# A change to a kernel

A Trainium2 kernel in raw Bass. Each change is traced through the code before it is run; then its result is given, and at the end why.

## The inputs

From the reference program:

~~~python
D_MODEL = 1024
BATCH = 1
SEQ = 512
DEPTH = 2
N_A = DEPTH // 2
N_B = DEPTH - N_A
N_HEADS = 16
HEAD_DIM = D_MODEL // N_HEADS
CONV_W = 3
D_FF = 2816
Q_BLOCK = 128
EPS = 1e-6
DEPTH_2 = 1
GLA_HEADS = 4
GLA_DK = D_MODEL // 2 // GLA_HEADS
GLA_DV = D_MODEL // GLA_HEADS
GLA_QK_W = GLA_HEADS * GLA_DK
GLA_V_W = GLA_HEADS * GLA_DV
GLA_GATE_RANK = 16
GLA_GATE_NORMALIZER = 16.0
GLA_LOG_GATE_MIN = -0.5
GLA_CHUNK = 64
SWA_HEADS = 8
SWA_KV_HEADS = 2
SWA_HEAD_DIM = 128
SWA_Q_W = SWA_HEADS * SWA_HEAD_DIM
SWA_KV_W = SWA_KV_HEADS * SWA_HEAD_DIM
SWA_WINDOW = 128
SWA_BLOCK = 128
ROPE_THETA = 10000.0
D_FF_2 = -(-8 * D_MODEL // (3 * 256)) * 256
NORM_EPS = 1e-6
IN_SPLITS = (GLA_QK_W, GLA_QK_W, GLA_V_W, GLA_V_W, GLA_GATE_RANK, GLA_GATE_RANK,
             SWA_Q_W, SWA_KV_W, SWA_KV_W, D_MODEL, D_MODEL)
D_IN = sum(IN_SPLITS)
_drawn_inputs = setup_inputs
def setup_inputs(seed=0):
    out = dict(first_inputs(seed))
    for name, value in second_inputs(seed + 1).items():
        if name != "x":
            out[name + "_2"] = value
    return out
def setup_inputs(seed=0):
    import zlib
    import numpy as np
    out = dict(_drawn_inputs(seed))
    spreads = {}
    factors = {'attn_norm': 2.751,
     'ffn_norm': 4.208,
     'kv_norm': 8.0,
     'k_norm': 8.0,
     'q_norm': 8.0,
     'norm_mix_g_2': 4.615,
     'gla_gate_bias_fwd_2': 8.0,
     'gla_gate_up_bwd_2': 2.685,
     'gla_gate_bias_bwd_2': 64.0,
     'gla_out_norm_g_2': 27.096,
     'swa_q_norm_g_2': 23.423,
     'swa_k_norm_g_2': 23.124,
     'swa_sinks_2': 8.0,
     'norm_ffn_g_2': 16.435}
    for name, (base, spread) in spreads.items():
        noise = np.random.default_rng([zlib.crc32(name.encode()), seed]).standard_normal(out[name].shape)
        drawn = base * np.exp(spread * noise) if base else spread * noise
        out[name] = __import__('jax').numpy.asarray(drawn.astype(out[name].dtype))
    for name, factor in factors.items():
        out[name] = (out[name] * factor).astype(out[name].dtype)
    return out
~~~

## The kernel

This version passes the check below. Parts that the changes do not touch are left out, as marked.

~~~python
from contextlib import ExitStack
import numpy as np
import concourse.bass as bass
from concourse import mybir
F32 = mybir.dt.float32
F32R = mybir.dt.float32r
BF16 = mybir.dt.bfloat16
ACT = mybir.ActivationFunctionType
ALU = mybir.AluOpType
AX = mybir.AxisListType
P = 128
S = 512
D = 1024
KT = D // P
TB = S // P
FF = 2816
FT = FF // P
EPS = 1e-6
# ... lines 19 to 22 left out
GH = 4
GDK = 128
CH = 64
NCH = S // CH
GATE_RANK = 16
SWA_GROUPS = 2
SWA_Q = 4
G_Q, G_K, G_V, G_R, G_LR = 0, 512, 1024, 2048, 3072
S_Q, S_K, S_V, GA, GB = 3104, 4128, 4384, 4640, 5664
(R_ATTN, R_FFN, R_KV, R_MIX, R_FFN2, R_ACONV, R_GBF, R_GBB, R_OUTG, R_SQG, R_SKG, R_QN, R_KN,
 R_BF) = (0, 16, 32, 40, 48, 56, 80, 84, 88, 90, 91, 92, 93, 94)
N_PRM = 96
# ... lines 35 to 38 left out
class WeightPhase:
# ... lines 40 to 50 left out
    def unit(self, i, j):
        return i * self.U + (self.base + j)
# ... lines 53 to 61 left out
class Steps:
    def __init__(self, engine, sem):
        self.engine, self.sem = engine, sem
# ... lines 65 to 80 left out
    def link(self, ins):
        self.n += 1
        ins.then_inc(self.sem, 1)
        self.engine.wait_ge(self.sem, self.value())
def loop(engine, iters, body, steps=None, start=0):
# ... lines 86 to 99 left out
def build(nc, T, out, stop=99):
    with ExitStack() as ctx:
        sems = {}
        def sem(name):
            if name not in sems:
                sems[name] = ctx.enter_context(nc.semaphore(name))
            return sems[name]
        pos = [(nc.sbuf_base + 31) // 32 * 32]
        def at(name, shape, dt, offset=None):
            size = int(np.prod(shape[1:])) * (2 if dt == BF16 else 4)
            if offset is None:
                offset = pos[0]
                pos[0] += (size + 31) // 32 * 32
            return nc.alloc_sbuf_tensor_at(name, shape, dt, offset=offset)
        XT = at("XT", [P, KT, S], F32)
        XH = at("XH", [P, KT, S], F32R)
        XL = at("XL", [P, KT, S], F32R)
        raw_at, RAW = [], []
# ... lines 118 to 120 left out
        ring_at = []
        WH, WL = [], []
# ... lines 123 to 127 left out
        W = []
# ... lines 129 to 131 left out
        IDF = at("IDF", [P, P], F32)
        ONE = at("ONE", [P, P], F32)
        ONE64 = at("ONE64", [P, P], F32)
        IDB = at("IDB", [P, P], BF16)
        MCAUSAL = at("MCAUSAL", [P, P], BF16)
        MUPPER = at("MUPPER", [P, P], BF16)
        PRM = at("PRM", [P, N_PRM], F32)
        FC = at("FC", [P, 2 * N_FC], F32)
        SINK = at("SINK", [P, 8], F32)
        COL = at("COL", [P, 40], F32)
        EPSC, ONEC, TICK = COL[:, 0:1], COL[:, 1:2], COL[:, 2:3]
        NEGM, RS, RINV = COL[:, 4:8], COL[:, 8:12], COL[:, 12:16]
        SNEG, SRS, SINV, SESK = [[COL[:, c + d:c + d + 4] for d in (0, 16)] for c in (4, 8, 12, 16)]
        SMAX = COL[:, 36:40]
        BIG = pos[0]
        assert BIG + 2 * FT * S * 4 <= nc.sbuf_usable_end, (BIG, nc.sbuf_usable_end)
        KB = 1024
        XIN = at("XIN", [P, TB, D], F32, BIG)
        PROW = at("PROW", [P, 3, P], F32, BIG + 16 * KB)
        CST = at("CST", [P, C_GF], F32, BIG + 18 * KB)
# ... lines 152 to 168 left out
        CT = at("CT", [P, TB, HEADS], F32, BIG + 88 * KB)
        assert BIG + 88 * KB + 4 * TB * HEADS <= nc.sbuf_usable_end
        QB = list(range(TB))[::-1]
        PROB = [PQ[:, 0:128], PQ[:, 128:384], PQ[:, 384:768], W[7][:, 0:S]]
# ... lines 173 to 184 stand in the diff
        SL = at("SL", [P, NCH - 1, 2 * P], F32R, BIG + 75 * KB)
        ST = [at(f"ST{k}", [P, 2 * P], F32, BIG + (82 + k) * KB) for k in range(2)]
        SCH = at("SCH", [P, S], F32R, BIG + 84 * KB)
        SCL = at("SCL", [P, S], F32R, BIG + 86 * KB)
        SC0 = at("SC0", [P, S], F32, BIG + 86 * KB)
        UP = at("UP", [2 * GATE_RANK, 2 * GH * GDK], F32, BIG + 68 * KB)
        GMASK = [W[9][:, 0:P], W[9][:, P:2 * P]]
        EBL = [W[9][:, 2 * P + d * NCH:2 * P + (d + 1) * NCH] for d in range(2)]
        YSH = at("YSH", [P, KT, S], F32R, BIG + 32 * KB)
        YSL = at("YSL", [P, KT, S], F32R, BIG + 48 * KB)
        SKH, SKL = [at(n, [P, S], F32R, BIG + (64 + 2 * k) * KB) for k, n in enumerate(("SKH", "SKL"))]
        SVH, SVL = [at(n, [P, TB, P], F32R, BIG + (68 + 2 * k) * KB) for k, n in enumerate(("SVH", "SVL"))]
        SQH = [at(f"SQH{t}", [P, S], F32R, BIG + (72 + 4 * t) * KB) for t in range(SWA_Q)]
        SQL = [at(f"SQL{t}", [P, S], F32R, BIG + (74 + 4 * t) * KB) for t in range(SWA_Q)]
        SROT = at("SROT", [P, S], F32, ring_at[3])
        SPH = [at("SPH0", [P, S], F32R, W_at[1]), at("SPH1", [P, S], F32R, raw_at[3])]
        SPL = [at("SPL0", [P, S], F32R, W_at[5]), at("SPL1", [P, S], F32R, raw_at[3] + 2 * KB)]
        SPROB = [[W[k][:, 0:3 * P] for k in (2, 3, 4, 6)],
                 [at(f"SPROB{t}", [P, 3 * P], F32, ring_at[3] + 2 * t * KB) for t in range(SWA_Q)]]
        MGH = at("MGH", [P, KT, S], F32R, BIG + 64 * KB)
# ... lines 205 to 210 stand in the diff
            bank = (0, 1)[n % 2] if n // 2 < 2 else (4, 5)[n % 2]
            return bank, slice(n // 2 % 2 * 2 * P, (n // 2 % 2 + 1) * 2 * P)
        PS = ctx.enter_context(nc.psum_tensor("PS", [P, 8, S], F32))
        cums = nc.dram_tensor("cums", (HEADS, S), F32, kind="Internal").ap()
# ... lines 215 to 217 left out
        def wphase(ring, iters, units):
            return WeightPhase(stream, ring, iters, units)
        def col(base, step=P):
            return lambda i: i * step + base
        a_in, a_out = rows(T["a_w_in"][0]), rows(T["a_w_out"][0])
# ... lines 223 to 225 left out
        w_in, w_og, w_os, w_out = [rows(T[n][0]) for n in ("w_in_2", "w_o_gla_2", "w_o_swa_2", "w_out_2")]
        def square_units(w, n=4):
            return [(w, 0, KT, col(j * P, n * P)) for j in range(n)]
        def ffn_phases(l):
# ... lines 230 to 235 left out
            return wphase(4, FT // 2, u), wphase(3, KT // 2, d)
        ph = {}
        ph["mix"] = wphase(3, KT, [(a_in, 0, KT, col(D)), (a_in, 0, KT, col(2 * D)), (a_in, 0, KT, col(0))])
        ph["mix_out"] = wphase(4, 2, square_units(a_out))
        if stop > 1:
            ph["up0"], ph["down0"] = ffn_phases(0)
        if stop > 2:
            ph["forget"] = wphase(4, 1, [(kvf, 0, KT, lambda i: 2 * D + HEADS - P)])
            ph["attn"] = wphase(4, PAIRS, [(kvf, 0, KT, col(0)), (kvf, 0, KT, col(D)),
                                           (qg, 0, KT, col(0)), (qg, 0, KT, col(D))])
            ph["attn_out"] = wphase(4, 2, square_units(b_out))
        if stop > 3:
# ... lines 248 to 254 stand in the diff
                               [(w_in, 0, KT, col(S_Q + t * P, SWA_Q * P)) for t in range(SWA_Q)] +
                               [(w_in, 0, KT, col(S_V))])
            ph["merge"] = wphase(2, KT, [(w_in, 0, KT, col(GA)), (w_in, 0, KT, col(GB)),
                                         (w_og, 0, KT, col(0)), (w_os, 0, KT, col(0))])
            ph["out2"] = wphase(2, 2, square_units(w_out))
            stream["owner"][2] = stream["owner"][3] = stream["units"] - 1
        if stop > 5:
            ph["up2"], ph["down2"] = ffn_phases(2)
# ... lines 263 to 266 left out
        def window_out(t, i, q):
            c = slice(q * P, (q + 1) * P)
# ... lines 269 to 277 left out
        def _(sp):
            for t in range(TB):
                sp.dma_start(XIN[:, t, :], T["x"][0, t * P:(t + 1) * P, :]).then_inc(sem("x_loaded"), 16)
# ... lines 281 to 314 left out
        def _(pe):
            def unit(p, i, j, bank, xh, xl, first=True, last=True, ready=None):
                pe.wait_ge(split_done, p.unit(i, j) + 1)
                s, (_, k0, nk, _) = p.slot(j), p.units[j]
                for k in range(nk):
                    if ready:
                        pe.wait_ge(ready[0], ready[2] + ready[1] * (k0 + k + 1))
                    o = PS[:, bank, :]
                    pe.matmul(o, WH[s][:, k, :], xh[:, k0 + k, :], start=first and k == 0, stop=False)
                    pe.matmul(o, WH[s][:, k, :], xl[:, k0 + k, :], start=False, stop=False)
                    mm = pe.matmul(o, WL[s][:, k, :], xh[:, k0 + k, :], start=False, stop=last and k == nk - 1)
                mm.then_inc(unit_done, 1)
            def product(o, ah, al, bh, bl, start=True, stop=True, loose=False):
                pe.matmul(o, ah, bh, start=start, stop=False, skip_group_check=loose)
                pe.matmul(o, ah, bl, start=False, stop=False, skip_group_check=loose)
                return pe.matmul(o, al, bh, start=False, stop=stop, skip_group_check=loose)
# ... lines 331 to 375 left out
            def turn(b, h):
                H = 2 * b + h
                pe.wait_ge(sem("prob"), H * TB + TB)
                for j in range(TB):
                    for q in range(j, TB):
                        tr = pe.transpose(PS[:, 4 + j, (q - j) * P:(q - j + 1) * P],
# ... lines 382 to 397 left out
            def attention():
# ... lines 399 to 403 left out
                for t in range(TB):
                    tr = pe.transpose(PS[:, 1, t * P:(t + 1) * P], W[4][:, t * P:(t + 1) * P], IDF[:, :])
                tr.then_inc(sem("fg_t"), 1)
                p = ph["attn"]
                def body(i):
# ... lines 409 to 438 left out
                    for t in range(TB):
                        tr = pe.transpose(PS[:, 3, t * P:(t + 1) * P], W[5][:, t * P:(t + 1) * P], IDF[:, :])
                    tr.then_inc(sem("v_t"), 1)
# ... lines 442 to 449 left out
                residual(ph["attn_out"], 2, 1, OH, OL, (sem("o_low"), 1, 0),
                         [(sem("kq_read"), 2 * PAIRS), (sem("vg_read"), 2 * PAIRS)])
            def gates():
                pe.wait_ge(sem("resid"), tiles(3) + KT)
                unit(ph["lr"], 0, 0, 0, XH, XL, ready=(sem("xld"), 1, tiles(3)))
# ... lines 455 to 494 stand in the diff
                    pe.wait_ge(sem("gd_low"), n * 3 + 2)
                    if d == 1:
# ... lines 497 to 503 stand in the diff
                        tr = pe.transpose(PS[:, 3, t * P:(t + 1) * P], W[8][:, t * P:(t + 1) * P], IDF[:, :])
                    tr.then_inc(sem("g_kt_t"), 1)
                def keys_values(d):
                    n = 2 * i + d
                    pe.wait_ge(sem("gd_low"), n * 3 + 3)
                    for c in chunk_order(d):
                        r, b = slice(c % 2 * CH, c % 2 * CH + CH), c // 2
                        bank, cols = kv_place(c)
                        product(PS[:, bank, cols], KTH[r, b * P:(b + 1) * P], KTL[r, b * P:(b + 1) * P],
                                VGH[r, b, :], VGL[r, b, :]).then_inc(sem("g_kv"), 1)
                scores(0)
                pe.wait_ge(sem("g_read"), i * 6 + 4)
                for t in range(TB):
                    for u in range(2):
                        tr = pe.transpose(PS[:, 4 + t // 2, (t % 2 * 2 + u) * P:(t % 2 * 2 + u + 1) * P],
                                          W[3 + u][:, t * P:(t + 1) * P], IDF[:, :])
                tr.then_inc(sem("gv_t"), 1)
                unit(p, i, 4, 6, XH, XL)
                pe.wait_ge(sem("gv_low"), i * 2 + 2)
                keys_values(0)
                unit(p, i, 5, 7, XH, XL)
                scores(1)
                pe.wait_ge(sem("g_read"), i * 6 + 6)
# ... lines 527 to 537 stand in the diff
                def head_sum(n):
                    pe.wait_ge(sem("sw_sq"), i * 5 + (n + 1))
                    if n >= 2:
                        pe.wait_ge(sem("sw_v"), i * 5 + (n - 1))
                    pe.matmul(PS[:, 4 + n % 2, :], ONE[:, :], E[n % 2][:, :], start=True, stop=True).then_inc(sem("sw_sum"), 1)
                for j in range(6):
                    if j == 3 and later:
                        pe.wait_ge(sem("sw_out"), i * TB)
                    unit(p, i, j, j % 4, XH, XL)
# ... lines 547 to 549 left out
                for t in range(TB):
                    tr = pe.transpose(PS[:, 6, t * P:(t + 1) * P], W[9][:, t * P:(t + 1) * P], IDF[:, :])
                tr.then_inc(sem("sv_t"), 1)
                pe.wait_ge(sem("sv_low"), i + 1)
                pe.wait_ge(sem("sw_low"), i * 5 + 5)
                def scores(q):
# ... lines 556 to 558 left out
                    for t in range(SWA_Q):
# ... lines 560 to 563 left out
                        if q > 0:
                            mm = pe.matmul(PS[:, 4 + t, 0:P], IDB[:, :], MUPPER[:, :], start=False,
                                           stop=q == TB - 1, skip_group_check=True)
                        if q < TB - 1:
                            mm = pe.matmul(PS[:, 4 + t, (len(win) - 1) * P:len(win) * P], IDB[:, :], MCAUSAL[:, :],
                                           start=False, stop=True, skip_group_check=True)
                        mm.then_inc(sem("sw_scores"), 1)
                scores(0)
                for q in range(TB):
# ... lines 573 to 576 left out
                    for jj in range(len(win)):
                        if q > 0 and jj == 0:
                            pe.wait_ge(sem("sw_plow"), i * SEEN[TB] + SEEN[q])
                        for t in range(SWA_Q):
                            tr = pe.transpose(PS[:, jj, t * P:(t + 1) * P], SPROB[q % 2][t][:, jj * P:(jj + 1) * P], IDF[:, :])
                        tr.then_inc(sem("sw_pt"), 1)
# ... lines 583 to 589 left out
            def merge(i):
                p = ph["merge"]
                for j, (xh, xl) in enumerate(((XH, XL), (XH, XL), (YGH, YGL), (YSH, YSL))):
                    if isinstance(i, int) and i == 0:
                        if j == 3:
                            pe.wait_ge(sem("sw_out"), SWA_GROUPS * TB)
# ... lines 596 to 602 left out
            for l in range(2):
                tr = pe.transpose(PS[:, 2, P * (l + 1):P * (l + 1) + P], PROW[:, 1 + l, :], CST[:, C_ID:C_ID + P])
            tr.then_inc(sem("prm_t"), 1)
            pe.wait_ge(sem("x_loaded"), 16 * TB)
            for m in range(KT):
                if m >= 2:
                    pe.wait_ge(sem("resid"), tiles("_x") + m - 1)
                for t in range(TB):
                    tr = pe.transpose(PS[:, m % 2, t * P:(t + 1) * P], XIN[:, t, m * P:(m + 1) * P], CST[:, C_ID:C_ID + P])
                tr.then_inc(sem("xt"), 1)
            p = ph["mix"]
            pe.wait_ge(sem("resid"), tiles("_x") + KT)
            def mix(i):
                for j in range(3):
                    if not isinstance(i, int) or i > 0:
                        pe.wait_ge(sem(f"mix_{'chb'[j]}"), i * 1)
                    unit(p, i, j, j, XH, XL, ready=(sem("xld"), 1, tiles("_x")) if isinstance(i, int) and i == 0 and j == 0 else None)
# ... lines 620 to 622 left out
            residual(ph["mix_out"], 0, 1, BUH, BUL, (sem("mix_low"), 1, 0),
# ... lines 624 to 628 left out
            if stop > 3:
                ffn(1, 2)
            if stop > 4:
                gates()
# ... lines 633 to 639 stand in the diff
                         [(sem("mg_read"), 4 * KT), (sem("mg_read"), 4 * KT)])
            if stop > 5:
                ffn(2, 4)
            pe.wait_ge(sem("resid"), tiles(last_resid) + KT)
            for t in range(TB):
                for h in range(2):
# ... lines 646 to 648 left out
                    for m in range(4):
                        tr = pe.transpose(PS[:, 2 + n % 2, m * P:(m + 1) * P],
                                          XT[:, 4 * h + m, t * P:(t + 1) * P], IDF[:, :])
                    tr.then_inc(sem("out_t"), 1)
        @block.scalar
        def _(act):
            steps = Steps(act, sem("act_step"))
            link = steps.link
            def rsqrt(v, r, rr, ready, value, done):
                act.wait_ge(ready, value)
                link(act.activation(r, v, ACT.Ln))
                link(act.activation(r, r, ACT.Exp, scale=-0.5))
                act.activation(rr, r, ACT.Square).then_inc(done, 1)
            def norm(n):
                rsqrt(W[4][:, 0:S], W[5][:, 0:S], W[6][:, 0:S], sem("nv"), ORDER[n] + 1, sem("nrr"))
            def residual(n, iters, tpi, gains):
                def body(i):
                    for t in range(tpi):
# ... lines 667 to 673 left out
                        act.activation(W[2 + t % 2][:, 0:S], tile(XT, m), ACT.Square).then_inc(sem("sq"), 1)
                        for xh, _, row in gains:
                            act.activation(tile(xh, m), tile(XT, m), ACT.Copy,
                                           scale=column(PRM, m + row)).then_inc(sem("xhd"), 1)
# ... lines 678 to 692 left out
            def softmax(b, h):
                H = 2 * b + h
                for k, q in enumerate(QB):
                    act.wait_ge(sem("score_max"), H * TB + (k + 1))
                    pr = PROB[q][:, 0:(q + 1) * P]
                    act.activation(pr, pr, ACT.Exp, bias=NEGM[:, q:q + 1],
                                   accum_out=RS[:, q:q + 1]).then_inc(sem("exp"), 1)
# ... lines 700 to 725 left out
            def attention():
# ... lines 727 to 738 left out
                def body(i):
# ... lines 740 to 763 left out
                    act.copy(VH[:, :, :], PS[:, 3, :].rearrange("p (t c) -> p t c", t=TB)).then_inc(sem("v_high"), 1)
# ... lines 765 to 770 left out
            def gates():
                act.wait_ge(sem("up_zeroed"), 1)
                for d, name in enumerate(("gla_gate_up_fwd_2", "gla_gate_up_bwd_2")):
                    act.dma_start(UP[d * GATE_RANK:(d + 1) * GATE_RANK, d * GH * GDK:(d + 1) * GH * GDK],
                                  T[name][0]).then_inc(sem("up_loaded"), 16)
                norm(3)
                act.dma_start(W[9][:, 0:2 * P], T["consts"][:, C_GF:C_GF + 2 * P]).then_inc(sem("g_masks"), 16)
                for t in range(2 * GH):
                    z, sp = W[2 + t % 2][:, 0:S], W[4 + t % 2][:, 0:S]
                    act.wait_ge(sem("z_read"), t + 1)
                    link(act.activation(sp, z, ACT.Abs))
# ... lines 782 to 793 stand in the diff
                    act.copy(tile(YGH, i * 2 + u), W[3 + u][:, 0:S]).then_inc(sem("g_yhigh"), 1)
            def gla(i):
                later = not isinstance(i, int) or i > 0
                def decays(d):
                    act.wait_ge(sem("prm_ready"), 3)
                    act.activation(W[7][:, 0:S], tile(BC, i + GH * d), ACT.Exp).then_inc(sem("g_e"), 1)
                    act.activation(W[8][:, 0:S], tile(BC, i + GH * d), ACT.Exp, scale=-1.0).then_inc(sem("g_e"), 1)
# ... lines 801 to 807 stand in the diff
                    act.copy(KIH[:, :], W[8][:, 0:S]).then_inc(sem("gd_high"), 1)
                def high_tail_keys(d):
                    act.wait_ge(sem("g_kt_t"), 2 * i + (d + 1))
                    act.copy(KTH[:, :], PS[:, 3, :]).then_inc(sem("gd_high"), 1)
                def high_states(d):
                    n = 2 * i + d
                    if d == 1 or later:
                        act.wait_ge(sem("g_inter"), n * 1)
                    for s in range(NCH - 1):
                        act.wait_ge(sem("g_st"), n * (NCH - 1) + (s + 1))
                        act.copy(SH[:, s, :], ST[s % 2][:, :]).then_inc(sem("g_state_high"), 1)
                if later:
                    act.wait_ge(sem("g_sc_low"), i * 1)
                else:
                    act.wait_ge(sem("g_cum"), 2 * GH)
# ... lines 823 to 830 stand in the diff
                    act.copy(VGH[:, 2 * b:2 * b + 2, :], PS[:, 4 + b, :].rearrange("p (t c) -> p t c", t=2)).then_inc(sem("gv_high"), 1)
                act.wait_ge(sem("gd_low"), i * 6 + 2)
                decays(1)
                high_qk(1)
# ... lines 835 to 837 left out
                act.copy(SCH[:, :], W[7][:, 0:S]).then_inc(sem("g_sc_high"), 1)
                for u in range(2):
                    act.wait_ge(sem("g_read"), i * 6 + (5 + u))
                    act.activation(E[u][:, :], W[5 + u][:, 0:S], ACT.Exp, scale=-1.0).then_inc(sem("g_rexp"), 1)
                high_states(1)
            def swa(i):
                if isinstance(i, int) and i == 0:
                    act.wait_ge(sem("g_ylow"), 2 * GH)
                    for k in range(2):
                        act.dma_start(W[7 + k][:, 0:S], T["consts"][:, C_COS + k * S:C_COS + (k + 1) * S]).then_inc(sem("rope"), 16)
                def square(n):
                    act.wait_ge(sem("sw_read"), i * 6 + (n + 1))
                    act.activation(E[n % 2][:, :], W[(1, 9)[n % 2]][:, 0:S], ACT.Square).then_inc(sem("sw_sq"), 1)
                def head_rsqrt(n):
                    rsqrt(W[3][:, 0:S], W[2][:, 0:S], W[4][:, 0:S], sem("sw_v"), i * 5 + (n + 1), sem("sw_rr"))
# ... lines 853 to 855 left out
                for n in range(5):
                    act.wait_ge(sem("sw_x"), i * 5 + (n + 1))
                    act.copy((SQH[n - 1] if n else SKH)[:, :], W[(1, 9)[n % 2]][:, 0:S]).then_inc(sem("sw_high"), 1)
# ... lines 859 to 863 left out
                act.copy(SVH[:, :, :], PS[:, 6, :].rearrange("p (t c) -> p t c", t=TB)).then_inc(sem("sv_high"), 1)
                later = not isinstance(i, int) or i > 0
                def exps(q):
# ... lines 867 to 871 left out
                    for t in range(SWA_Q):
# ... lines 873 to 876 left out
                        act.activation(SPROB[q % 2][t][:, 0:len(win) * P], PS[:, 4 + t, 0:len(win) * P], ACT.Exp,
                                       bias=SNEG[q % 2][:, t:t + 1], accum_out=SRS[q % 2][:, t:t + 1]).then_inc(sem("sw_exp"), 1)
# ... lines 879 to 885 left out
                for q in range(TB):
                    if q < TB - 1:
                        exps(q + 1)
                    for jj in range(len(WIN[q])):
# ... lines 890 to 893 left out
                        act.copy(SPH[k % 2][:, :], PS[:, jj, :]).then_inc(sem("sw_phigh"), 1)
# ... lines 895 to 898 left out
                    act.copy(window_out(YSH, i, q), PS[:, 3, :].rearrange("p (t c) -> p t c", t=SWA_Q)).then_inc(sem("sw_ohigh"), 1)
            def merge(i):
# ... lines 901 to 905 left out
                act.copy(tile(MGH, i), W[3][:, 0:S]).then_inc(sem("mg_high"), 1)
            act.dma_start(CST[:, :], T["consts"][:, 0:C_GF]).then_inc(sem("consts"), 16)
            act.wait_ge(sem("zeroed"), 1)
            for to, src in PARAM_DMAS(PROW, T):
                act.dma_start(to, src).then_inc(sem("params"), 16)
            if stop > 4:
              act.dma_start(SINK[:, :], T["swa_sinks_2"][0].partition_broadcast(P)).then_inc(sem("sinks"), 16)
            residual("_x", 1, KT, [(XH, XL, R_ATTN)])
            norm("_x")
            def mix(i):
                act.wait_ge(sem("mix_bu"), i + 1)
                act.wait_ge(sem("prm_ready"), 3)
                act.copy(tile(BUH, i), W[4][:, 0:S]).then_inc(sem("mix_high"), 1)
            loop(act, KT, mix, steps)
            residual(0, 2, 4, [(XH, XL, R_FFN)] if stop > 1 else [])
            if stop > 1:
                ffn(0, 0, True, [(XH, XL, R_ATTN + KT)] if stop > 2 else [])
            if stop > 2:
                attention()
                residual(2, 2, 4, [(XH, XL, R_FFN + KT)] if stop > 3 else [])
            if stop > 3:
                ffn(1, 2, True, [(XH, XL, R_MIX)] if stop > 4 else [])
            if stop > 4:
                gates()
# ... lines 930 to 936 stand in the diff
            if stop > 5:
                ffn(2, 4, False, [])
        @block.vector
        def _(dve):
            steps = Steps(dve, sem("dve_step"))
            link = steps.link
            def newton(v, r, rr, ready, value, out_, signal=None):
                dve.wait_ge(ready, value)
                link(dve.tensor_tensor(v, v, rr, ALU.mult))
                link(dve.tensor_scalar(v, v, -0.5, 1.5, ALU.mult, ALU.add))
                ins = dve.tensor_tensor(out_, r, v, ALU.mult)
                if signal is None:
                    link(ins)
                else:
                    ins.then_inc(signal, 1)
            def norm(n):
                dve.wait_ge(sem("nsum"), ORDER[n] + 1)
                dve.tensor_scalar(W[4][:, 0:S], PS[:, 7, :], 1.0 / D, EPS, ALU.mult, ALU.add).then_inc(sem("nv"), 1)
                newton(W[4][:, 0:S], W[5][:, 0:S], W[6][:, 0:S], sem("nrr"), ORDER[n] + 1, W[0][:, 0:S])
            def residual(n, iters, tpi, gains, take):
                def body(i):
                    for t in range(tpi):
# ... lines 959 to 966 left out
                        else:
                            dve.wait_ge(sem("acc"), tiles(n) + m)
                            dve.tensor_tensor(acc, acc, sq, ALU.add).then_inc(sem("acc"), 1)
                        for g, (xh, xl, row) in enumerate(gains):
                            dve.wait_ge(sem("xhd"), tiles(n) + m + 1)
                            dve.scalar_tensor_tensor(tile(xl, m), tile(XT, m), column(PRM, m + row),
                                                     tile(xh, m).bitcast(F32), ALU.mult,
                                                     ALU.subtract).then_inc(sem("xld"), 1)
                loop(dve, iters, body, steps)
            def add_products(p, groups):
                def take(i, t, m):
                    dve.wait_ge(unit_done, p.unit(i, t * groups + groups - 1) + 1)
# ... lines 979 to 1052 left out
            def attention():
# ... lines 1054 to 1064 left out
                dve.tensor_tensor_scan(W[4][:, 0:S], W[5][:, 0:S], W[3][:, 0:S], 0.0, ALU.mult, ALU.add).then_inc(sem("fg_c"), 1)
# ... lines 1066 to 1069 left out
                def read(i, j, w, name, n):
                    dve.wait_ge(unit_done, p.unit(i, j) + 1)
# ... lines 1072 to 1076 left out
                def body(i):
# ... lines 1078 to 1103 left out
                    link(dve.tensor_scalar(W[6][:, 0:S], W[6][:, 0:S], 1.0, None, ALU.add))
                    link(dve.reciprocal(W[6][:, 0:S], W[6][:, 0:S]))
                    dve.wait_ge(sem("v_high"), i + 1)
                    dve.tensor_tensor(VL[:, :, :], PS[:, 3, :].rearrange("p (t c) -> p t c", t=TB),
                                      VH[:, :, :].bitcast(F32), ALU.subtract).then_inc(sem("v_low"), 1)
                body(0)
                loop(dve, PAIRS, body, steps, start=1)
                for h in range(2):
                    softmax(PAIRS - 1, h)
                    low_probs(PAIRS - 1, h)
                    take_out(PAIRS - 1, h)
# ... lines 1115 to 1120 stand in the diff
                dve.tensor_tensor(W[1][r, 0:S], PS[r, 0, :], W[0][r, 0:S], ALU.mult).then_inc(sem("lr"), 1)
                link(dve.memset(W[7][:, 0:S], 1.0))
                link(dve.memset(W[7][:, 0:S:CH], 0.0))
                def cumulate(t):
                    z, sp, lg = W[2 + t % 2][:, 0:S], W[4 + t % 2][:, 0:S], W[6][:, 0:S]
                    dve.wait_ge(sem("z_sp"), t + 1)
                    link(dve.scalar_tensor_tensor(lg, z, 0.0, sp, ALU.min, ALU.subtract))
                    link(dve.tensor_scalar(lg, lg, 1.0 / 16.0, -0.5, ALU.mult, ALU.max))
                    o = BC[:, t, :]
                    if t >= GH:
                        lg, o = lg[:, ::-1], o[:, ::-1]
                    dve.tensor_tensor_scan(o, W[7][:, 0:S], lg, 0.0, ALU.mult, ALU.add).then_inc(sem("g_cum"), 1)
# ... lines 1133 to 1153 stand in the diff
                                      ALU.subtract).then_inc(sem("g_ylow"), 1)
            def gla(i):
                p = ph["gla"]
                later = not isinstance(i, int) or i > 0
                w7, w8 = W[7][:, 0:S], W[8][:, 0:S]
                def read(j):
                    dve.wait_ge(unit_done, p.unit(i, j) + 1)
                    bank = PS[:, (2, 4, 0, 1, 6, 7)[j], :]
                    if j == 0:
                        ins = dve.scalar_tensor_tensor(W[1][:, 0:S], bank, GDK ** -0.5, W[0][:, 0:S], ALU.mult, ALU.mult)
                    else:
                        ins = dve.tensor_tensor(W[1 + j][:, 0:S], bank, W[0][:, 0:S], ALU.mult)
                    ins.then_inc(sem("g_read"), 1)
                def decay(d):
                    n = 2 * i + d
                    dve.wait_ge(sem("g_e"), n * 2 + 2)
                    link(dve.tensor_copy(EBL[d], W[7][:, CH - 1:S:CH] if d == 0 else W[7][:, 0:S:CH]))
                    dve.wait_ge(sem("g_read"), i * 6 + 2)
# ... lines 1172 to 1178 stand in the diff
                    dve.tensor_tensor(w8.rearrange("p (n c) -> p n c", n=NCH), w8.rearrange("p (n c) -> p n c", n=NCH),
                                      EBL[d].unsqueeze(2).to_broadcast([P, NCH, CH]), ALU.mult).then_inc(sem("g_kt"), 1)
                def masked_scores(d, to):
                    dve.wait_ge(sem("g_scores"), i * 2 + (d + 1))
                    return dve.tensor_tensor(to.rearrange("p (t c) -> p t c", t=TB),
                                             PS[:, 2, :].rearrange("p (t c) -> p t c", t=TB),
                                             GMASK[d].unsqueeze(1).to_broadcast([P, TB, P]), ALU.mult)
                def low_tail_keys(d):
                    dve.wait_ge(sem("gd_high"), (2 * i + d) * 3 + 3)
                    dve.tensor_tensor(KTL[:, :], PS[:, 3, :], KTH[:, :].bitcast(F32), ALU.subtract).then_inc(sem("gd_low"), 1)
                def states(d):
                    n = 2 * i + d
                    def low_state(s):
                        dve.wait_ge(sem("g_state_high"), n * (NCH - 1) + (s + 1))
                        dve.tensor_tensor(SL[:, s, :], ST[s % 2][:, :], SH[:, s, :].bitcast(F32),
                                          ALU.subtract).then_inc(sem("g_state_low"), 1)
                    for s, c in enumerate(chunk_order(d)):
                        bank, cols = kv_place(c)
                        dve.wait_ge(sem("g_kv"), n * (NCH - 1) + (4 if s < 4 else NCH - 1))
                        if s >= 2:
                            dve.wait_ge(sem("g_state_low"), n * (NCH - 1) + (s - 1))
                        elif d == 1 or later:
                            dve.wait_ge(sem("g_state_low"), n * (NCH - 1))
                        if s == 0:
                            ins = dve.tensor_copy(ST[0][:, :], PS[:, bank, cols])
                        else:
                            dve.wait_ge(sem("g_st"), n * (NCH - 1) + s)
                            ins = dve.scalar_tensor_tensor(ST[s % 2][:, :], ST[(s + 1) % 2][:, :], EBL[d][:, c:c + 1],
                                                           PS[:, bank, cols], ALU.mult, ALU.add)
                        ins.then_inc(sem("g_st"), 1)
                        if s > 0:
                            low_state(s - 1)
# ... lines 1211 to 1220 stand in the diff
                low_tail_keys(0)
                for b in range(2):
                    dve.wait_ge(sem("gv_high"), i * 2 + (b + 1))
                    dve.tensor_tensor(VGL[:, 2 * b:2 * b + 2, :], PS[:, 4 + b, :].rearrange("p (t c) -> p t c", t=2),
                                      VGH[:, 2 * b:2 * b + 2, :].bitcast(F32), ALU.subtract).then_inc(sem("gv_low"), 1)
# ... lines 1226 to 1229 left out
                link(masked_scores(1, w7))
                dve.wait_ge(sem("g_sc0"), i + 1)
                dve.tensor_tensor(w7, w7, SC0[:, :], ALU.add).then_inc(sem("g_sc"), 1)
                low_tail_keys(1)
                dve.wait_ge(sem("g_sc_high"), i + 1)
                dve.tensor_tensor(SCL[:, :], w7, SCH[:, :].bitcast(F32), ALU.subtract).then_inc(sem("g_sc_low"), 1)
                states(1)
                for u in range(2):
# ... lines 1238 to 1241 left out
                    ins = dve.tensor_tensor(r, r, e, ALU.mult)
                    if u == 0:
                        link(ins)
                    else:
                        ins.then_inc(sem("g_silu"), 1)
            def swa(i):
# ... lines 1248 to 1251 left out
                later = not isinstance(i, int) or i > 0
                w = [W[k][:, 0:S] for k in range(10)]
                def read(j):
                    dve.wait_ge(unit_done, p.unit(i, j) + 1)
# ... lines 1256 to 1258 left out
                def rotate(n):
# ... lines 1260 to 1263 left out
                    for a, b in ((slice(0, 64), slice(64, 128)), (slice(64, 128), slice(0, 64))):
                        ins = dve.scalar_tensor_tensor(SROT[b, :], x[a, 0:S], PRM[a, gain:gain + 1], W[8][a, 0:S],
# ... lines 1266 to 1313 left out
            def merge(i):
# ... lines 1315 to 1325 left out
                dve.tensor_tensor(tile(MGL, i), W[3][:, 0:S], tile(MGH, i).bitcast(F32), ALU.subtract).then_inc(sem("mg_low"), 1)
# ... lines 1327 to 1348 left out
            def mix(i):
                dve.wait_ge(unit_done, p.unit(i, 0) + 1)
                dve.tensor_tensor(W[5][:, 0:S], PS[:, 0, :], W[0][:, 0:S], ALU.mult).then_inc(sem("mix_c"), 1)
                dve.wait_ge(unit_done, p.unit(i, 1) + 1)
# ... lines 1353 to 1356 left out
                dve.wait_ge(unit_done, p.unit(i, 2) + 1)
# ... lines 1358 to 1361 left out
                dve.tensor_tensor(tile(BUL, i), W[4][:, 0:S], tile(BUH, i).bitcast(F32), ALU.subtract).then_inc(sem("mix_low"), 1)
            loop(dve, KT, mix, steps)
            residual(0, 2, 4, [(XH, XL, R_FFN)] if stop > 1 else [], add_products(ph["mix_out"], 1))
            if stop > 1:
                ffn(0, 0, True, [(XH, XL, R_ATTN + KT)] if stop > 2 else [])
            if stop > 2:
                attention()
                residual(2, 2, 4, [(XH, XL, R_FFN + KT)] if stop > 3 else [], add_products(ph["attn_out"], 1))
            if stop > 3:
                ffn(1, 2, True, [(XH, XL, R_MIX)] if stop > 4 else [])
            if stop > 4:
                gates()
# ... lines 1374 to 1379 stand in the diff
            if stop > 5:
                ffn(2, 4, False, [])
            for t in range(TB):
                for h in range(2):
# ... lines 1384 to 1386 left out
def PARAM_DMAS(PROW, T):
# ... lines 1388 to 1390 left out
    for row, a in ((R_ATTN, T["attn_norm"][0]), (R_ATTN + KT, T["attn_norm"][1]), (R_FFN, T["ffn_norm"][0]),
# ... lines 1392 to 1426 left out
def kernel(**inputs):
# ... lines 1428 to 1430 left out
    arrays, T = {}, {}
    for name, a in {**inputs, "consts": constants()}.items():
        a = np.ascontiguousarray(a)
        arrays[f"in_{name}"] = a
        T[name] = nc.dram_tensor(f"in_{name}", a.shape, F32, kind="ExternalInput").ap()
# ... lines 1436 to 1439 left out
~~~

## The check

Each version is built for the chip and then run in the instruction-level simulator with its race detector on. The run must end, and the outputs must be finite and agree with the reference within bounds. A version can fail by a data race, a semaphore race, a deadlock, NaN or inf, wrong values, a read of memory that it has not written, or a refusal by the build. The simulator fills memory that was never written with NaN and refuses most reads of bytes that still belong to an earlier tile.

## Change 1, to the kernel above

~~~diff
--- before.py
+++ after.py
@@ -173,12 +173,14 @@
         YGH = at("YGH", [P, KT, S], F32R, BIG)
         YGL = at("YGL", [P, KT, S], F32R, BIG + 16 * KB)
         BC = at("BC", [P, 2 * GH, S], F32, BIG + 32 * KB)
-        QDH0, QDL0, KIH, KIL, KTH, KTL = [at(n, [P, S], F32R, BIG + (48 + 2 * k) * KB)
-                                          for k, n in enumerate(("QDH0", "QDL0", "KIH", "KIL", "KTH", "KTL"))]
-        QDH = [QDH0, at("QDH1", [P, S], F32R, ring_at[3])]
-        QDL = [QDL0, at("QDL1", [P, S], F32R, ring_at[3] + 2 * KB)]
-        T0, T1 = [at(f"T{k}", [P, S], F32, ring_at[3] + (4 + 2 * k) * KB) for k in range(2)]
+        KIH, KIL, KTH, KTL = [at(n, [P, S], F32R, BIG + (52 + 2 * k) * KB)
+                              for k, n in enumerate(("KIH", "KIL", "KTH", "KTL"))]
+        QDH = [at(f"QDH{d}", [P, NCH, 2 * CH], F32R, ring_at[2 + d]) for d in range(2)]
+        QDL = [at(f"QDL{d}", [P, NCH, 2 * CH], F32R, ring_at[2 + d] + 4 * KB) for d in range(2)]
+        SQ = [at(f"SQ{k}", [P, 2 * P], F32, raw_at[2] + k * KB) for k in range(TB)]
         E = [at(f"E{k}", [P, S], F32, raw_at[3] + 2 * k * KB) for k in range(2)]
+        ON = at("ON", [P, TB, 2 * P], F32, raw_at[3])
+        GSS, GR, GRR = COL[:, 4:8], COL[:, 8:12], COL[:, 12:16]
         VGH = at("VGH", [P, TB, 2 * P], F32R, BIG + 60 * KB)
         VGL = at("VGL", [P, TB, 2 * P], F32R, BIG + 64 * KB)
         SH = at("SH", [P, NCH - 1, 2 * P], F32R, BIG + 68 * KB)
@@ -205,6 +207,12 @@
         MGL = at("MGL", [P, KT, S], F32R, ring_at[2])
         WIN = [list(range(max(0, q - 1), min(TB - 1, q + 1) + 1)) for q in range(TB)]
         SEEN = [sum(len(w) for w in WIN[:q]) for q in range(TB + 1)]
+        def gla_out(b):
+            return PS[:, 6 + b // 2, b % 2 * 2 * P:(b % 2 + 1) * 2 * P]
+        def chunk_alone(t, c):
+            flat = t.rearrange("p n c -> p (n c)")
+            at_ = 2 * c * CH - c % 2 * CH
+            return flat[:, at_:at_ + P]
         def chunk_order(d):
             return [n if d == 0 else NCH - 1 - n for n in range(NCH - 1)]
         def kv_place(n):
@@ -248,7 +256,7 @@
             ph["up1"], ph["down1"] = ffn_phases(1)
         if stop > 4:
             ph["lr"] = wphase(4, 1, [(w_in, 0, KT, lambda i: G_LR)])
-            ph["gla"] = wphase(3, GH, [(w_in, 0, KT, col(G_Q)), (w_in, 0, KT, col(G_K)),
+            ph["gla"] = wphase(2, GH, [(w_in, 0, KT, col(G_Q)), (w_in, 0, KT, col(G_K)),
                                        (w_in, 0, KT, col(G_V, 256)), (w_in, 0, KT, col(G_V + P, 256)),
                                        (w_in, 0, KT, col(G_R, 256)), (w_in, 0, KT, col(G_R + P, 256))])
             ph["swa"] = wphase(3, SWA_GROUPS, [(w_in, 0, KT, col(S_K))] +
@@ -455,40 +463,46 @@
                 row_sums(3)
                 pe.wait_ge(sem("up_loaded"), 32)
                 pe.wait_ge(sem("lr"), 1)
-                for t in range(2 * GH):
+            def gate_tiles(two):
+                for t in two:
                     if t >= 2:
                         pe.wait_ge(sem("z_read"), t - 1)
-                    pe.matmul(PS[:, 1 + t % 2, :], UP[:, t * P:(t + 1) * P], W[1][0:2 * GATE_RANK, 0:S],
+                    pe.matmul(PS[:, 6 + t % 2, :], UP[:, t * P:(t + 1) * P], W[1][0:2 * GATE_RANK, 0:S],
                               start=True, stop=True).then_inc(sem("z"), 1)
             def gla_inter(i, d):
                 n = 2 * i + d
                 for s, c in enumerate(chunk_order(d)):
                     to = c + 1 if d == 0 else c - 1
-                    t = slice(to * CH, (to + 1) * CH)
                     pe.wait_ge(sem("g_state_low"), n * (NCH - 1) + (s + 1))
-                    for u in range(2):
-                        v = slice(u * P, (u + 1) * P)
-                        mm = product(PS[:, 6 + u, t], SH[:, s, v], SL[:, s, v], QDH[d][:, t], QDL[d][:, t],
-                                     start=d == 0 and s == 0, stop=d == 1 and s == NCH - 2, loose=True)
+                    mm = product(gla_out(to // 2), chunk_alone(QDH[d], to), chunk_alone(QDL[d], to), SH[:, s, :], SL[:, s, :],
+                                 start=d == 0 and to in (1, NCH // 2), stop=d == 1 and to in (0, NCH // 2), loose=True)
                 mm.then_inc(sem("g_inter"), 1)
-            def gla_sum(i):
-                pe.wait_ge(sem("g_sq"), i * 2 + 2)
-                pe.matmul(PS[:, 3, :], ONE[:, :], E[0][:, :], start=True, stop=False)
-                pe.matmul(PS[:, 3, :], ONE[:, :], E[1][:, :], start=False, stop=True).then_inc(sem("g_sum"), 1)
+            def gla_turn(i):
+                pe.wait_ge(sem("g_on"), i * TB + TB)
+                for u in range(2):
+                    for b in range(TB):
+                        tr = pe.transpose(PS[:, (3, 5)[u], b * P:(b + 1) * P], ON[:, b, u * P:(u + 1) * P], IDF[:, :])
+                tr.then_inc(sem("g_ot"), 1)
             def gla(i):
                 p = ph["gla"]
                 later = not isinstance(i, int) or i > 0
                 if later:
                     pe.wait_ge(sem("g_sc"), i * 1)
                 else:
-                    pe.wait_ge(sem("z_read"), 2 * GH)
+                    gate_tiles((0, 1))
                 unit(p, i, 0, 2, XH, XL)
                 if later:
                     gla_inter(i - 1, 1)
+                else:
+                    gate_tiles((2, 3))
                 unit(p, i, 1, 4, XH, XL)
+                if not later:
+                    gate_tiles((4, 5))
+                unit(p, i, 2, 0, XH, XL)
                 if later:
-                    gla_sum(i - 1)
-                unit(p, i, 2, 0, XH, XL)
+                    gla_turn(i - 1)
+                else:
+                    gate_tiles((6, 7))
                 unit(p, i, 3, 1, XH, XL)
                 def scores(d):
                     n = 2 * i + d
@@ -497,7 +511,8 @@
                         pe.wait_ge(sem("g_sc0"), i + 1)
                     for b in range(TB):
                         c = slice(b * P, (b + 1) * P)
-                        mm = product(PS[:, 2, c], KIH[:, c], KIL[:, c], QDH[d][:, c], QDL[d][:, c])
+                        q = [t[:, 2 * b:2 * b + 2, 0:CH] for t in (QDH[d], QDL[d])]
+                        mm = product(PS[:, 2, c].rearrange("p (n c) -> p n c", n=2), KIH[:, c], KIL[:, c], q[0], q[1])
                     mm.then_inc(sem("g_scores"), 1)
                     pe.wait_ge(sem("g_kt"), n + 1)
                     for t in range(TB):
@@ -527,11 +542,10 @@
                 gla_inter(i, 0)
                 keys_values(1)
                 pe.wait_ge(sem("g_sc_low"), i + 1)
-                for u in range(2):
-                    for b in range(TB):
-                        c = slice(b * P, (b + 1) * P)
-                        product(PS[:, 6 + u, c], VGH[:, b, u * P:(u + 1) * P], VGL[:, b, u * P:(u + 1) * P],
-                                SCH[:, c], SCL[:, c], start=False, stop=False, loose=True)
+                for b in range(TB):
+                    c = slice(b * P, (b + 1) * P)
+                    product(gla_out(b), SCH[:, c], SCL[:, c], VGH[:, b, :], VGL[:, b, :],
+                            start=False, stop=False, loose=True)
             def swa(i):
                 p = ph["swa"]
                 later = not isinstance(i, int) or i > 0
@@ -633,7 +647,7 @@
                 gla(0)
                 loop(pe, GH, gla, start=1)
                 gla_inter(GH - 1, 1)
-                gla_sum(GH - 1)
+                gla_turn(GH - 1)
                 loop(pe, SWA_GROUPS, swa)
                 loop(pe, KT, merge)
                 residual(ph["out2"], 4, 1, MGH, MGL, (sem("mg_low"), 1, 0),
@@ -782,12 +796,11 @@
                     link(act.activation(sp, sp, ACT.Exp, scale=-1.0))
                     act.activation(sp, sp, ACT.Ln, bias=ONEC).then_inc(sem("z_sp"), 1)
             def gla_square(i):
-                act.wait_ge(sem("g_silu"), i + 1)
                 act.wait_ge(sem("g_inter"), i * 2 + 2)
-                for u in range(2):
-                    act.activation(E[u][:, :], PS[:, 6 + u, :], ACT.Square).then_inc(sem("g_sq"), 1)
-            def gla_norm(i):
-                rsqrt(T0[:, :], T1[:, :], E[0][:, :], sem("g_nv"), i + 1, sem("g_nrr"))
+                for b in range(TB):
+                    act.activation(SQ[b][:, :], gla_out(b), ACT.Square, accum_out=GSS[:, b:b + 1]).then_inc(sem("g_sq"), 1)
+                rsqrt(GSS[:, :], GR[:, :], GRR[:, :], sem("g_nv"), i + 1, sem("g_nrr"))
+            def gla_high(i):
                 for u in range(2):
                     act.wait_ge(sem("g_y"), i * 2 + (u + 1))
                     act.wait_ge(sem("prm_ready"), 3)
@@ -801,7 +814,7 @@
                 def high_qk(d):
                     n = 2 * i + d
                     act.wait_ge(sem("g_qk"), n * 2 + 1)
-                    act.copy(QDH[d][:, :], W[7][:, 0:S]).then_inc(sem("gd_high"), 1)
+                    act.copy(QDH[d][:, :, 0:CH], W[7][:, 0:S].rearrange("p (n c) -> p n c", n=NCH)).then_inc(sem("gd_high"), 1)
                     if d == 1:
                         act.wait_ge(sem("g_scores"), i * 2 + 1)
                     act.wait_ge(sem("g_qk"), n * 2 + 2)
@@ -823,8 +836,9 @@
                 decays(0)
                 if later:
                     gla_square(i - 1)
-                    gla_norm(i - 1)
                 high_qk(0)
+                if later:
+                    gla_high(i - 1)
                 high_tail_keys(0)
                 act.wait_ge(sem("gv_t"), i + 1)
                 for b in range(2):
@@ -930,7 +944,7 @@
                 gla(0)
                 loop(act, GH, gla, steps, start=1)
                 gla_square(GH - 1)
-                gla_norm(GH - 1)
+                gla_high(GH - 1)
                 loop(act, SWA_GROUPS, swa, steps)
                 loop(act, KT, merge, steps)
                 residual(4, 2, 4, [(XH, XL, R_FFN2)] if stop > 5 else [])
@@ -1115,6 +1129,9 @@
                 low_out(PAIRS - 1)
             def gates():
                 dve.memset(UP[:, :], 0.0).then_inc(sem("up_zeroed"), 1)
+                for d in range(2):
+                    dve.memset(QDH[d][:, :, CH:2 * CH].bitcast(F32), 0.0)
+                    link(dve.memset(QDL[d][:, :, CH:2 * CH].bitcast(F32), 0.0))
                 norm(3)
                 dve.wait_ge(unit_done, ph["lr"].unit(0, 0) + 1)
                 r = slice(0, 2 * GATE_RANK)
@@ -1133,21 +1150,24 @@
                     dve.wait_ge(sem("g_cum"), t + 1)
                 for t in range(2 * GH):
                     dve.wait_ge(sem("z"), t + 1)
-                    dve.tensor_scalar(W[2 + t % 2][:, 0:S], PS[:, 1 + t % 2, :], PRM[:, R_GBF + t:R_GBF + t + 1], None,
+                    dve.tensor_scalar(W[2 + t % 2][:, 0:S], PS[:, 6 + t % 2, :], PRM[:, R_GBF + t:R_GBF + t + 1], None,
                                       ALU.add).then_inc(sem("z_read"), 1)
                     if t > 0:
                         cumulate(t - 1)
                 cumulate(2 * GH - 1)
                 dve.wait_ge(sem("g_masks"), 16)
             def gla_norm(i):
-                dve.wait_ge(sem("g_sum"), i + 1)
-                dve.tensor_scalar(T0[:, :], PS[:, 3, :], 1.0 / (2 * P), EPS, ALU.mult, ALU.add).then_inc(sem("g_nv"), 1)
-                newton(T0[:, :], T1[:, :], E[0][:, :], sem("g_nrr"), i + 1, E[0][:, :])
+                dve.wait_ge(sem("g_sq"), i * TB + TB)
+                dve.tensor_scalar(GSS[:, :], GSS[:, :], 1.0 / (2 * P), EPS, ALU.mult, ALU.add).then_inc(sem("g_nv"), 1)
+                newton(GSS[:, :], GR[:, :], GRR[:, :], sem("g_nrr"), i + 1, GRR[:, :])
+                dve.wait_ge(sem("g_silu"), i + 1)
+                for b in range(TB):
+                    dve.tensor_scalar(ON[:, b, :], gla_out(b), GRR[:, b:b + 1], None, ALU.mult).then_inc(sem("g_on"), 1)
+            def gla_gate(i):
+                dve.wait_ge(sem("g_ot"), i + 1)
                 for u in range(2):
-                    o = W[3 + u][:, 0:S]
-                    link(dve.scalar_tensor_tensor(o, PS[:, 6 + u, :], PRM[:, R_OUTG + u:R_OUTG + u + 1], E[0][:, :],
-                                                  ALU.mult, ALU.mult))
-                    dve.tensor_tensor(o, o, W[5 + u][:, 0:S], ALU.mult).then_inc(sem("g_y"), 1)
+                    dve.scalar_tensor_tensor(W[3 + u][:, 0:S], PS[:, (3, 5)[u], :], PRM[:, R_OUTG + u:R_OUTG + u + 1],
+                                             W[5 + u][:, 0:S], ALU.mult, ALU.mult).then_inc(sem("g_y"), 1)
                 for u in range(2):
                     dve.wait_ge(sem("g_yhigh"), i * 2 + (u + 1))
                     dve.tensor_tensor(tile(YGL, i * 2 + u), W[3 + u][:, 0:S], tile(YGH, i * 2 + u).bitcast(F32),
@@ -1172,7 +1192,8 @@
                     dve.tensor_tensor(w7, W[1][:, 0:S], w7, ALU.mult).then_inc(sem("g_qk"), 1)
                     dve.tensor_tensor(w8, W[2][:, 0:S], w8, ALU.mult).then_inc(sem("g_qk"), 1)
                     dve.wait_ge(sem("gd_high"), n * 3 + 1)
-                    dve.tensor_tensor(QDL[d][:, :], w7, QDH[d][:, :].bitcast(F32), ALU.subtract).then_inc(sem("gd_low"), 1)
+                    dve.tensor_tensor(QDL[d][:, :, 0:CH], w7.rearrange("p (n c) -> p n c", n=NCH),
+                                      QDH[d][:, :, 0:CH].bitcast(F32), ALU.subtract).then_inc(sem("gd_low"), 1)
                     dve.wait_ge(sem("gd_high"), n * 3 + 2)
                     dve.tensor_tensor(KIL[:, :], w8, KIH[:, :].bitcast(F32), ALU.subtract).then_inc(sem("gd_low"), 1)
                     dve.wait_ge(sem("gd_low"), n * 3 + 2)
@@ -1211,10 +1232,12 @@
                     low_state(NCH - 2)
                 if later:
                     gla_norm(i - 1)
-                    dve.wait_ge(sem("g_ylow"), i * 2)
                 read(0)
                 read(1)
                 decay(0)
+                if later:
+                    gla_gate(i - 1)
+                    dve.wait_ge(sem("g_ylow"), i * 2)
                 read(2)
                 read(3)
                 masked_scores(0, SC0[:, :]).then_inc(sem("g_sc0"), 1)
@@ -1374,6 +1397,7 @@
                 gla(0)
                 loop(dve, GH, gla, steps, start=1)
                 gla_norm(GH - 1)
+                gla_gate(GH - 1)
                 loop(dve, SWA_GROUPS, swa, steps)
                 loop(dve, KT, merge, steps)
                 residual(4, 2, 4, [(XH, XL, R_FFN2)] if stop > 5 else [], add_products(ph["out2"], 1))
~~~

### Trace

1. The hunks, in order.
- Allocation: `QDH[d]`, `QDL[d]` become [P,8,128] F32R at `ring_at[2+d]` and +4 KB. New `SQ` at `raw_at[2]`, `ON` [P,4,256] at `raw_at[3]` over `E`, `GSS/GR/GRR` in `COL[:,4:16]`.
- Helpers `gla_out(b)` (banks 6, 7) and `chunk_alone`.
- `ph["gla"]` ring 3 to 2.
- PE: gate matmuls move to banks 6/7 and interleave with `gla(0)` units; `gla_inter` writes token-major; `gla_turn` transposes `ON` into banks 3, 5; `scores` uses 3-D operands; intra product goes to `gla_out(b)`.
- ACT: `gla_square` with `accum_out`, `gla_high`, `high_qk` writes the data halves.
- DVE: memsets of the padding halves in `gates`, new `gla_norm`, `gla_gate`, reordered `gla`.

2. Layout. `KIH` was at (48+4) KB, now 52 KB: unchanged. `chunk_alone`: c=2 gives offset 256, data then zeros; c=1 gives 128−64=64, zeros of chunk 0 then data of chunk 1; c=7 gives 896−64=832, end 960 ≤ 1024. Odd chunks land in output rows 64..127, even in 0..63, matching block `to // 2`.

3. Accumulation flags. d=0 visits `to`=1..7: `to`=1 starts bank 6, `to`=4 starts bank 7 (block 2). The Trainium skill, PSUM — Partial Sum Buffer, states that a start clears the written-bits of the whole bank and later writes overwrite where bits are clear. So `to`=2 overwrites block 1, `to`=3 adds; `to`=6 overwrites block 3. M=128 covers all quadrants. d=1 visits `to`=6..0, with stop at 4 (last in bank 7) and 0 (last in bank 6). The sums are right.

4. Which name do the memsets write? `dve.memset(QDH[d][:, :, CH:2 * CH].bitcast(F32), 0.0)` writes float32 into a tensor that `product` reads as F32R. In the printed code every F32R matmul operand is written under its F32R name (`act.copy(QDH...)`, `dve.tensor_tensor(QDL...)`), and `.bitcast(F32)` appears only on reads. Does the build require a float32r-typed producer? The Trainium skill does not say, apart from treating float32 to float32r as a cast on DMA. The question stays open; zero has the same bits in both types.

5. When do the memsets run? They are the second to fifth instructions of DVE `gates()`, before `norm(3)`, with no wait but that of `link`. They write `ring_at[2]` and `ring_at[3]`, weight-ring slots. Earlier users: `up1` has ring 4, `down1` ring 3, so slot 2 held `down1` weights. DVE `ffn(1, 2, ...)` ends in `residual`, whose `take` waits `unit_done` up to the last down unit; PE reads of those slots have finished, and their writers finished before `split_done`.

6. Later users: `ph["lr"] = wphase(4, 1, ...)` has ring 4, and `unit` uses `p.slot(j)`. The slot function is left out. If it is the running unit number modulo ring, `lr` could land in slot 2 or 3; the split into `WH/WL` would then race with the memsets, and PE reads it only after `resid`, in parallel with DVE `gates`. If it is `j % ring`, the slot is 0. Evidence in printed lines: phases change ring size freely (3, 4, 4, 3), units per iteration are multiples of ring (mix 3/3, attn 4/4, gla 6/3, now 6/2, swa 6/3, merge 4/2), as a hardware loop needs a static slot per j; `lr` and `forget` have 1 unit, one iteration. The mapping itself is unseen, so no fault is charged.

7. `swa` keeps ring 3 and so uses slot 2, where `QDH[0]`, `QDL[0]` now live. Last read of `QD[0]` is `gla_inter(3, 0)`, on PE after `unit(p, 3, 5, ...)`. The `swa` weight stream prefetches as soon as a slot's previous owner is done. `stream["owner"][2] = ...units - 1` is set after `out2` only; nothing printed makes slot 2 wait for the end of GLA. The previous weight owner of slot 2 is a `down1` unit, long finished. With `j % 3`, swa unit j=2 takes slot 2. The stream is sequential: swa units 0 and 1 need slots 0 and 1, freed by gla units (3,4) and (3,5). Unit (3,5) completes before `scores(1)`, `gla_inter(3, 0)`. The split of swa unit 2 into slot 2 then waits only for its raw load and the owner count. No printed semaphore links it to `g_inter`.

8. Raw buffers. `SQ` sits at `raw_at[2]`, new; `E` already sat in `raw_at[3]`. How many raw buffers the stream uses is left out. If raw follows the slot, swa unit 2's DMA lands in `raw_at[2]` while `gla_square(3)` writes `SQ` after `g_inter` 8; that would be the same conflict as step 7. The diff leaves the swa phase untouched apart from context, so both conflicts stand unless the left-out stream code waits.

9. Banks 6/7 for the gates. PE `row_sums(3)` writes bank 7; DVE `norm(3)` reads it before the `lr` increment, and PE waits `lr` 1. Closed. Gate t≥2 waits `z_read` t−1. `unit(p,0,4,6)` overwrites bank 6 after `g_read` 4, which follows DVE `gates`. Units into banks 2, 4, 0, 1: bank 0 was read by the `lr` multiply. Closed. Gate matmuls read `W[1]`; `read(0)` overwrites it after `z` 8. No cycle: ring slots free on `unit_done` alone.

10. `gla_turn(i−1)`: `g_on` 4i needs `g_sq`, needing `g_inter` 2i, issued earlier on PE. Bank 3's last reader `low_tail_keys(1)` and bank 5's `states(1)` precede `gla_norm` on DVE; `g_on` follows linked instructions. Bank 3 is rewritten in `scores(0)` after `g_kt`, incremented in `decay(0)`, which now comes before `gla_gate(i−1)` on DVE. So for i=1: PE waits `g_kt` 3, transposes `W[8]` into bank 3, while `gla_gate(0)` reads `PS[:, 3, :]` for u=0. Does any PE wait cover it? `gd_low` n*3+2 = 8 comes from `decay(0)`; `g_kt` 3 likewise; `g_read` 10 is waited only after `scores(0)`. `g_y` is waited by ACT only, and PE waits on nothing from ACT that follows `gla_high` before that transpose: `high_qk(0)` precedes `gla_high`. The removed order had `gla_norm` reading bank 3 before `read(0)`. Now the DVE read and the PE write are both released by the end of `decay(0)`, with nothing between them. Every wait of `scores` from `gd_low` to the transpose is printed, so this rests on visible lines. The same page warns that two engines on one bank × quadrant collide.

11. Remaining. `E` against `ON`: ACT writes `E` after `g_read` i*6+5, after `g_ot`; `ON` waits `g_silu`. `GSS` rewrite in trip i follows `g_inter`, after earlier reads. The first three memsets without a wait touch disjoint bytes. Trip i=3's tail `gla_turn(3)` has no competing bank 3 write until swa waits.

12. Weighing. A build refusal over the float32 memset (step 4) would come first but rests on unknown behaviour. The bank 3 conflict (step 10) is unordered on every schedule, first in trip i=1. The slot 2 conflict (steps 7, 8) comes later and depends on unseen lines. The forecast is a data race on PSUM bank 3 between the tail-key transpose and `gla_gate`.

Verdict before the run: it fails with a data race (chance of passing: 5 in 100).

### Result

The version failed with a data race.

~~~text
PsumBankConflict: PSUM bank conflict (core 0): PE WRITE(PS) and the earlier DVE READ(PS) both use PSUM bank 3, partitions 0-31, and nothing orders them: the earlier instruction is DVE instruction #1104 and engine PE is only synchronized with DVE instructions through #1103.
Prior Instruction I-10549 : DVE TensorScalarPtr wait:S[g_ot]>=1 out=[dt.float32@W3_67_set:[[512, 128], [1, 512]]] in=[dt.float32@PS_set+1536:[[4096, 128], [1, 512]], dt.float32@PRM_80_set+88:[[96, 128], [1, 1]], dt.float32@W5_69_set:[[512, 128], [1, 512]]] op0=AluOpType.mult reverse0=False op1=AluOpType.mult reverse1=False apply_transpose=False is_tensor_scalar_addr=False is_scalar_tensor_tensor=True is_tensor_tensor_scan=False negate_second_output=False  update:S[g_y]++1
Current Instruction I-5005 :  PE Matmult wait:S[g_kt]>=3 out=[dt.float32@PS_set+1536:[[4096, 128], [1, 128]]] in=[dt.float32@IDF_74_set:[[128, 128], [1, 128]], dt.float32@W8_72_set:[[512, 128], [1, 128]]] start_tensor_calc=True stop_tensor_calc=True is_transpose=True tile_size=(128, 128) tile_position=(0, 0) 
~~~

## Trying a fix

Step 10 found it: DVE #1104, `gla_gate(0)` waiting `g_ot`, reads bank 3; the PE transpose waiting `g_kt`>=3 knows only #1103. A `g_y` wait before that transpose supplies the order. Steps 7 and 8: ring 2 for `swa` likely spares `QDH[0]`, `QDL[0]`, `SQ`.

~~~diff
--- before.py
+++ after.py
@@ -260,5 +260,5 @@
                                        (w_in, 0, KT, col(G_V, 256)), (w_in, 0, KT, col(G_V + P, 256)),
                                        (w_in, 0, KT, col(G_R, 256)), (w_in, 0, KT, col(G_R + P, 256))])
-            ph["swa"] = wphase(3, SWA_GROUPS, [(w_in, 0, KT, col(S_K))] +
+            ph["swa"] = wphase(2, SWA_GROUPS, [(w_in, 0, KT, col(S_K))] +
                                [(w_in, 0, KT, col(S_Q + t * P, SWA_Q * P)) for t in range(SWA_Q)] +
                                [(w_in, 0, KT, col(S_V))])
@@ -516,4 +516,6 @@
                     mm.then_inc(sem("g_scores"), 1)
                     pe.wait_ge(sem("g_kt"), n + 1)
+                    if d == 0 and later:
+                        pe.wait_ge(sem("g_y"), i * 2)
                     for t in range(TB):
                         tr = pe.transpose(PS[:, 3, t * P:(t + 1) * P], W[8][:, t * P:(t + 1) * P], IDF[:, :])
~~~

At trip `i`, `g_y` reaches `2 * i` once both reads of `gla_gate(i - 1)` are done, and these need only `g_ot`, which PE raised earlier, so no cycle forms. The next `g_y` follows a later `gla_turn`. Six `swa` units divide evenly over two slots, as in `gla`. The remaining risks are the unseen stream code and the end of GLA, where `swa` unit 3 reuses bank 3 behind left-out waits. A pass is likelier than not. Chance of passing: 83 in 100.

The patched version passed the check.

The run confirms the `g_y` wait, which cures the fault; the patched version was not run on a chip. Given up are the overlap of the tail-key transposes with both `gla_gate` reads, though bank 3 needs just the first, and a third weight slot for `swa`. That ring hunk rests on a guess at left-out stream code, and no run tested it alone. The forecast's waits behind `swa` unit 3 are left out too.

## Why change 1 failed

The rule comes from the Trainium skill, PSUM — Partial Sum Buffer: two engines on one bank × quadrant need a semaphore between them. By that page, if the two accesses overlapped in time, a chip would report a collision with status 1004 and the reader would mostly get wrong data. Before the change, `gla_norm` read bank 3 ahead of `read(0)` and `decay(0)`, so the `g_kt` wait covered the read.

The trace in hindsight. Step 10 holds and decided the case.

The runs settle step 4 for this build: the float32 memsets were accepted. The `lr` slot doubt of step 6 drew no report, and the patched version keeps ring 4. The slot 2 and raw buffer conflicts of steps 7 and 8 stay untested: the failing run stopped in trip i=1, before `swa`, and the patched version gives `swa` ring 2.

Step 5 rested on the left-out `ffn` and slot code. Steps 6 to 8 rested on the left-out slot and stream code, as did step 9's "free on `unit_done` alone". Step 11's "until swa waits" has no printed wait for i=0 before unit 3: the `sw_out` wait needs `later`. The patched version passed, so the left-out lines likely supply that order.

To carry over. When a change moves a PSUM read later in its engine's order, find the next access to that bank by another engine. Check that some wait ahead of that access, directly or through other engines, counts an increment by that read, by a later compute instruction of the reading engine or by a later drain of it, or that a draining all-engine barrier stands between the two. An increment that came after the read in the old order may now come before it.
